# A change to a kernel

A Trainium2 kernel in Tile. Each change is traced through the code before it is run; then its result is given, and at the end why.

## The inputs

From the reference program:

~~~python
D_MODEL = 1024
BATCH = 1
SEQ = 512
DEPTH = 1
HEAD_DIM = 64
FOX_HEADS = 8
FOX_WIDTH = FOX_HEADS * HEAD_DIM
DIFF_HEADS = 4
DIFF_QK_DIM = 64
DIFF_V_DIM = 2 * DIFF_QK_DIM
DIFF_WIDTH = DIFF_HEADS * DIFF_V_DIM
MIX_WIDTH = FOX_WIDTH + DIFF_WIDTH
D_FF = ((8 * D_MODEL + 767) // 768) * 256
BLOCK_Q = 128
EPS = 1e-6
NEG_INF = -1e30
SPLIT_SIZES = (
    FOX_WIDTH,
    FOX_WIDTH,
    FOX_WIDTH,
    FOX_HEADS,
    2 * DIFF_HEADS * DIFF_QK_DIM,
    2 * DIFF_HEADS * DIFF_QK_DIM,
    DIFF_WIDTH,
)
IN_WIDTH = sum(SPLIT_SIZES)
GRID_W = 64
NA_HEADS = 8
NA_HEAD_DIM = 64
D_ATTN = NA_HEADS * NA_HEAD_DIM
NA_KH = 8
NA_KW = 16
Q_BLOCK_W = 16
K_BLOCK_W = 2 * NA_KW
N_COL_BLOCKS = GRID_W // Q_BLOCK_W
CONV_CH = 512
CONV_K = 31
D_FF_2 = 2816
FFN_CONV_K = 3
D_IN = 3 * D_ATTN + 2 * CONV_CH + 2 * D_MODEL
NEG = -1e30
_drawn_inputs = setup_inputs
def setup_inputs(seed=0):
    out = dict(first_inputs(seed))
    for name, value in second_inputs(seed + 1).items():
        if name != "x":
            out[name + "_2"] = value
    return out
def setup_inputs(seed=0):
    import zlib
    import numpy as np
    out = dict(_drawn_inputs(seed))
    spreads = {}
    factors = {'lambda_k1': 2.77,
     'lambda_q2': 2.911,
     'diff_norm_g': 4.305,
     'ffn_norm_g': 3.79,
     'b_in_2': 7.908,
     'rpb_2': 7.176,
     'conv_dw_b_2': 8.0,
     'conv_ln_g_2': 2.676,
     'conv_ln_b_2': 21.683,
     'ffn_dw_b_2': 7.623}
    for name, (base, spread) in spreads.items():
        noise = np.random.default_rng([zlib.crc32(name.encode()), seed]).standard_normal(out[name].shape)
        drawn = base * np.exp(spread * noise) if base else spread * noise
        out[name] = __import__('jax').numpy.asarray(drawn.astype(out[name].dtype))
    for name, factor in factors.items():
        out[name] = (out[name] * factor).astype(out[name].dtype)
    return out
~~~

## The kernel

This version passes the check below.

~~~python
import math
from collections import deque
from contextlib import ExitStack
import numpy as np
import concourse.bacc as bacc
import concourse.bass as bass
import concourse.tile as tile
from concourse import mybir
from concourse.bass_utils import run_bass_kernel_spmd as _run
F32 = mybir.dt.float32
F32R = mybir.dt.float32r
BF16 = mybir.dt.bfloat16
I32 = mybir.dt.int32
AF = mybir.ActivationFunctionType
ALU = mybir.AluOpType
PSUM = bass.MemoryType.PSUM
DRAM = bass.MemoryType.DRAM
P = 128
T = 512
D = 1024
KD = D // P
FF = 2816
KF = FF // P
EPS = 1e-6
NEG = -(2.0 ** 100)
LAM_INIT = 0.8 - 0.6 * math.exp(-0.3 * 0)
CONV_K = 31
CONV_B = 4
_VEC = {}
_n = 0
for _name, _cols in (
    ("gffn", 8), ("gfin", 8), ("n1", 8), ("n2", 8), ("bin", 32),
    ("cw", 4 * CONV_K), ("cb", 4), ("lg", 4), ("lb", 4), ("fw", 44 * 3), ("fb", 44),
    ("dg", 1), ("bf", 1),
):
    _VEC[_name] = (_n, _cols)
    _n += _cols
NVEC = _n
C_MASK, C_DIST, NCST = 0, 128, 640
def body(tc, A, out):
    nc = tc.nc
    act, dve, pool, pe = nc.scalar, nc.vector, nc.gpsimd, nc.tensor
    ctx = ExitStack()
    con = ctx.enter_context(tc.tile_pool(name="con", bufs=1))
    wp = ctx.enter_context(tc.tile_pool(name="wp", bufs=3))
    sm = ctx.enter_context(tc.tile_pool(name="sm", bufs=2))
    ps = ctx.enter_context(tc.tile_pool(name="ps", bufs=4, space=PSUM))
    dr = ctx.enter_context(tc.tile_pool(name="dr", bufs=2, space=DRAM))
    def bank(tag, name):
        return ps.tile([P, 512], F32, tag=tag, name=name, bufs={"A": 4, "B": 3, "C": 1}[tag])
    def four(i, name):
        return [bank(t, f"{name}{j}") for j, t in enumerate("AAAA" if i % 2 == 0 else "BBBC")]
    def copy_hi(dst, src, scale=1.0):
        act.activation(dst, src, AF.Copy, scale=scale)
    def wload(src, n, shape, pieces=1, before=None):
        raw = wp.tile([P, 1024], F32, tag="raw", name="w_raw", bufs=2)[:, :n]
        hi = wp.tile([P, 1024], F32R, tag="whi", name="w_hi")[:, :n]
        lo = wp.tile([P, 1024], F32R, tag="wlo", name="w_lo")[:, :n]
        for i in range(pieces):
            c = slice(i * n // pieces, (i + 1) * n // pieces)
            if before:
                before(i)
            nc.sync.dma_start(raw[:, c], src[:, c])
            copy_hi(hi[:, c], raw[:, c])
            dve.tensor_tensor(lo[:, c], raw[:, c], hi[:, c].bitcast(F32), ALU.subtract)
        a, b = shape
        return (hi.rearrange("p (a b) -> p a b", a=a), lo.rearrange("p (a b) -> p a b", a=a))
    steps = deque()
    last = []
    def push(unit):
        if last:
            steps.extend(last[0]["T"])
        if unit:
            steps.extend(unit["S"])
        if last:
            steps.extend(last[0]["V"])
        last[:] = [unit] if unit else []
    aside = deque()
    pace = [0.0, 0.0]
    def beside():
        pace[1] += pace[0]
        while aside and pace[1] >= 1.0:
            with tc.high_priority(offset=-800):
                aside.popleft()()
            pace[1] -= 1.0
        if not aside:
            pace[1] = 0.0
    def host(left):
        for _ in range(-(-len(steps) // left)):
            steps.popleft()()
        beside()
    def mm3(dst, wh, wl, xh, xl, first, last):
        pe.matmul(dst, wh, xh, start=first, stop=False)
        pe.matmul(dst, wh, xl, start=False, stop=False)
        pe.matmul(dst, wl, xh, start=False, stop=last)
    def rsqrt(z, n, name):
        y = sm.tile([P, 16], F32, tag="rs_y", name=f"y_{name}", bufs=6)[:, :n]
        a = sm.tile([P, 16], F32, tag="rs_a", name=f"a_{name}")[:, :n]
        dve.tensor_scalar(y.bitcast(I32), z.bitcast(I32), -0.5, float(0x5F3759DF), ALU.mult, ALU.add)
        for _ in range(3):
            dve.tensor_tensor(a, y, y, ALU.mult)
            dve.scalar_tensor_tensor(a, a, -0.5, z, ALU.mult, ALU.mult)
            dve.scalar_tensor_tensor(y, a, 1.5, y, ALU.add, ALU.mult)
        return y
    def bcast(col, name, tag="rb"):
        d = dr.tile([T], F32, tag="bc", name=f"d_{name}", bufs=4)
        b = sm.tile([P, T], F32, tag=tag, name=f"b_{name}", bufs=1 if tag == "rb" else 2)
        nc.sync.dma_start(d.rearrange("(b p) -> p b", p=P), col)
        nc.sync.dma_start(b, d.partition_broadcast(P))
        return b, d
    def spread(col, name, tag):
        t = bank(tag, f"sp_{name}")
        for b in range(4):
            pe.matmul(t[:, b * P:(b + 1) * P], col[:, b:b + 1].broadcast_to([P, P]), ident, start=True, stop=True)
        return t
    ident = con.tile([P, P], F32, name="ident")
    vec = con.tile([P, NVEC], F32, name="vec")
    xres = con.tile([P, KD + 1, T], F32, name="xres")
    at0 = [0]
    def X(k):
        return xres[:, (at0[0] + k) % 9, :]
    xh = con.tile([P, KD, T], F32R, name="xh")
    xl = con.tile([P, KD, T], F32R, name="xl")
    idb = con.tile([P, P], BF16, name="idb")
    maskb = con.tile([P, P], BF16, name="maskb")
    ones = con.tile([P, 1], F32, name="ones")
    def V(name, k=0, n=1):
        o = _VEC[name][0]
        return vec[:, o + k:o + k + n]
    g1 = con.tile([P, KD], F32, name="g1")
    nc.sync.dma_start(g1, A["g1"])
    dve.memset(ones, 1.0)
    act.activation(maskb[:, 0:1], ones, AF.Copy)
    tmp = ctx.enter_context(tc.tile_pool(name="tmp", bufs=2))
    def token_sums(src, name):
        t = bank("B", f"st_{name}")
        for b in range(4):
            pe.transpose(t[:, b * P:(b + 1) * P], src[:, b * P:(b + 1) * P], ident)
        s = sm.tile([P, 4], F32, tag="ts", name=f"ts_{name}", bufs=4)
        dve.tensor_reduce(s, t.rearrange("p (b n) -> p b n", b=4), mybir.AxisListType.X, ALU.add)
        return s
    class Stats:
        def __init__(self, name, eng=pool):
            self.name = name
            self.eng = eng
            self.acc = None
        def add(self, src, scale=1.0):
            if self.acc is None:
                self.acc = tmp.tile([P, T], F32, tag="acc", name=f"acc_{self.name}")
                act.activation(self.acc, src, AF.Square, scale=scale)
                return
            sq = tmp.tile([P, T], F32, tag="sq", name=f"sq_{self.name}")
            act.activation(sq, src, AF.Square, scale=scale)
            self.eng.tensor_tensor(self.acc, self.acc, sq, ALU.add)
        def column(self, mul=1.0 / D, eps=EPS):
            z = sm.tile([P, 4], F32, tag="z", name=f"z_{self.name}", bufs=4)
            dve.tensor_scalar(z, token_sums(self.acc, self.name), mul, eps, ALU.mult, ALU.add)
            return z
    def split(k, g):
        copy_hi(xh[:, k, :], X(k), g)
        dve.scalar_tensor_tensor(xl[:, k, :], X(k), g, xh[:, k, :].bitcast(F32), ALU.mult, ALU.subtract)
    def group_kouter(w, g, banks, order=None, idle=0, ahead=0, before=None):
        n = len(banks)
        kk = 8 // n
        order = order or range(KD // kk)
        done = 0
        for kp in order:
            if before:
                before(kp)
            wh, wl = wload(w[g, kp], 1024, (kk, n * P))
            for q in range(kk):
                k = kp * kk + q
                for j, t in enumerate(banks):
                    c = slice(j * P, (j + 1) * P)
                    mm3(t, wh[:, q, c], wl[:, q, c], xh[:, k, :], xl[:, k, :], done == 0, done == KD - 1)
                done += 1
                if done > idle:
                    host(max(1, KD + 1 - done - ahead))
    def group_tokens(w, banks, before=None, after=None):
        for kp in range(KD // 2):
            ahead = before and (lambda i: before(kp, i))
            wh, wl = wload(w[kp], 1024, (2, 512), 2 if before and kp == 0 else 1, ahead)
            for q in range(2):
                k = kp * 2 + q
                for b, t in enumerate(banks):
                    th, tl = xh[:, k, b * P:(b + 1) * P], xl[:, k, b * P:(b + 1) * P]
                    pe.matmul(t, th, wh[:, q, :], start=k == 0, stop=False)
                    pe.matmul(t, th, wl[:, q, :], start=False, stop=False)
                    pe.matmul(t, tl, wh[:, q, :], start=False, stop=k == KD - 1)
                host(KD - k)
            if after:
                after(kp)
    def block_inner(w, m, kn, oh, ol, t, per=8):
        for k0 in range(0, kn, per):
            n = min(per, kn - k0)
            wh, wl = wload(w[m, :, k0 * P:(k0 + n) * P], n * P, (n, P))
            for q in range(n):
                k = k0 + q
                mm3(t, wh[:, q, :], wl[:, q, :], oh[:, k, :], ol[:, k, :], k == 0, k == kn - 1)
    def qk_split(pair, S, K, qsrc, ksrc, bq=None, bk=None):
        for c in (0, 1):
            r = slice(64 * c, 64 * c + 64)
            o = slice(64 - 64 * c, 128 - 64 * c)
            if bq is None:
                copy_hi(S[c][r, 0, :], qsrc[r])
                pool.tensor_tensor(S[c][r, 1, :], qsrc[r], S[c][r, 0, :].bitcast(F32), ALU.subtract)
                copy_hi(K[c][r, :], ksrc[r])
                pool.tensor_tensor(K[c][o, :], ksrc[r], K[c][r, :].bitcast(F32), ALU.subtract)
            else:
                act.activation(S[c][r, 0, :], qsrc[r], AF.Identity, bias=bq[r])
                dve.scalar_tensor_tensor(S[c][r, 1, :], qsrc[r], bq[r], S[c][r, 0, :].bitcast(F32), ALU.add, ALU.subtract)
                act.activation(K[c][r, :], ksrc[r], AF.Identity, bias=bk[r])
                dve.scalar_tensor_tensor(K[c][o, :], ksrc[r], bk[r], K[c][r, :].bitcast(F32), ALU.add, ALU.subtract)
            nc.sync.dma_start(S[c][o, :, :].bitcast(F32), S[c][r, :, :].bitcast(F32))
    a1 = ExitStack()
    ap = a1.enter_context(tc.tile_pool(name="a1", bufs=1))
    at = a1.enter_context(tc.tile_pool(name="a1t", bufs=2))
    mix = ap.tile([P, KD, T], F32, name="mix")
    pth = ap.tile([P, 11, P], F32R, name="pth")
    ptl = ap.tile([P, 11, P], F32R, name="ptl")
    pool.memset(pth[:, 0, :].bitcast(F32), 0.0)
    pool.memset(ptl[:, 0, :].bitcast(F32), 0.0)
    wfl = at.tile([P, KD, 64], F32R, name="wfl", tag="bc")
    pool.memset(wfl.bitcast(F32), 0.0)
    st = Stats("n1")
    def load_x(kp, i):
        for k in ((i,) if kp == 0 else (2 * kp, 2 * kp + 1)):
            nc.sync.dma_start(X(k), A["x"][k * P:(k + 1) * P, :])
            split(k, g1[:, k:k + 1])
    def stat_x(kp):
        for k in (2 * kp, 2 * kp + 1):
            st.add(X(k))
    db = four(0, "dv")
    group_tokens(A["w_dv"], db, load_x, stat_x)
    nc.sync.dma_start(ident, A["ident"])
    wfr = ap.tile([P, KD, 8], F32, name="wfr")
    nc.sync.dma_start(vec, A["vec"])
    nc.sync.dma_start(wfr, A["w_flog"])
    cst = ap.tile([P, NCST], F32, name="cst")
    nc.sync.dma_start(cst, A["cst"])
    copy_hi(wfl[:, :, 0:8], wfr)
    dve.tensor_tensor(wfl[:, :, 32:40], wfr, wfl[:, :, 0:8].bitcast(F32), ALU.subtract)
    r1 = rsqrt(st.column(), 4, "n1")
    rb, _ = bcast(r1, "n1")
    dvh = ap.tile([P, 4, 4, P], F32R, name="dvh", tag="vh")
    dvl = ap.tile([P, 4, 4, P], F32R, name="dvl", tag="vl")
    for b in range(4):
        t = db[b].rearrange("p (h d) -> p h d", h=4)
        copy_hi(dvh[:, b], t, r1[:, b:b + 1])
        dve.scalar_tensor_tensor(dvl[:, b], t, r1[:, b:b + 1], dvh[:, b].bitcast(F32), ALU.mult, ALU.subtract)
    act.activation(idb, ident, AF.Copy)
    act.activation(maskb, cst[:, C_MASK:C_MASK + P], AF.Copy)
    OFF = (0, 128, 384, 768)
    def transposes(e):
        def some(o, items):
            t = bank("B", "ptr")
            n = len(items) * P
            for x, (i, j) in enumerate(items):
                pe.transpose(t[:, x * P:(x + 1) * P], e[:, OFF[i] + j * P:OFF[i] + (j + 1) * P], ident)
            ho = pth[:, o:o + len(items), :].rearrange("p a b -> p (a b)")
            lo = ptl[:, o:o + len(items), :].rearrange("p a b -> p (a b)")
            copy_hi(ho, t[:, :n])
            dve.tensor_tensor(lo, t[:, :n], ho.bitcast(F32), ALU.subtract)
        return [
            lambda: some(1, [(0, 0), (1, 0), (2, 0), (3, 0)]),
            lambda: some(5, [(1, 1), (2, 1), (3, 1), (3, 3)]),
            lambda: some(9, [(2, 2), (3, 2)]),
        ]
    PV = ((0, slice(1, 5), 0), (1, slice(5, 8), 128), (2, slice(9, 11), 256), (3, slice(0, 9, 8), 256))
    def values(dst, vh, vl, js, first, last):
        for j, s, t0 in PV:
            if j in js:
                o = dst[:, t0:].rearrange("p (a b) -> p a b", b=P)
                pe.matmul(o, vh(j), pth[:, s, :], start=first and j == 0, stop=False)
                pe.matmul(o, vh(j), ptl[:, s, :], start=False, stop=False)
                pe.matmul(o, vl(j), pth[:, s, :], start=False, stop=last and j == 3)
    def softmax_block(t, n, bias, p, rs):
        nm = sm.tile([P, 1], F32, tag="nm", name="nm", bufs=6)
        dve.tensor_tensor_reduce(p[:, :n], t[:, :n], bias, -0.125, 3.0e38, ALU.add, ALU.min, nm)
        act.activation(p[:, :n], p[:, :n], AF.Exp, bias=nm, scale=-1.0, accum_out=rs)
    def qk_proj(w, p, name, tag="A", **kw):
        qb, kb = bank(tag, f"{name}q{p}"), bank(tag, f"{name}k{p}")
        group_kouter(w, p, (qb, kb), **kw)
        qf = at.tile([P, T], F32, tag="qf", name=f"{name}qf{p}", bufs=1)
        kf = at.tile([P, T], F32, tag="kf", name=f"{name}kf{p}", bufs=1)
        dve.tensor_tensor(qf, qb, rb, ALU.mult)
        dve.tensor_tensor(kf, kb, rb, ALU.mult)
        S = [at.tile([P, 2, T], F32R, tag="S", name=f"{name}S{p}{c}", bufs=4) for c in (0, 1)]
        K = [at.tile([P, T], F32R, tag="K", name=f"{name}K{p}{c}", bufs=4) for c in (0, 1)]
        qk_split(p, S, K, qf, kf)
        return S, K
    def causal_scores(S, K, i, mask):
        t = bank("B", "sc")
        n = max(256, (i + 1) * P)
        q = slice(i * P, (i + 1) * P)
        pe.matmul(t[:, :n], S[:, 0, q], K[:, :n], start=True, stop=False)
        pe.matmul(t[:, :n], S[:, 1, q], K[:, :n], start=False, stop=not mask)
        if mask:
            pe.matmul(t[:, q], idb, maskb, start=False, stop=True)
        return t
    lam = sm.tile([P, 2], F32, tag="lam", name="lam", bufs=1)
    lt = sm.tile([P, 64], F32, tag="lt", name="lt", bufs=1)
    lv = sm.tile([P, 4, 64], F32, tag="lv", name="lv", bufs=1)
    nc.sync.dma_start(lv.rearrange("p a b -> p (a b)"), A["lam"].partition_broadcast(P))
    for i in (0, 1):
        a, b = lv[:, 2 * i], lv[:, 2 * i + 1]
        dve.tensor_tensor(lt, a, b, ALU.mult)
        dve.tensor_reduce(lam[:, i:i + 1], lt, mybir.AxisListType.X, ALU.add)
    act.activation(lam, lam, AF.Exp)
    nlam = sm.tile([P, 1], F32, tag="nlam", name="nlam", bufs=1)
    dve.tensor_tensor(nlam, lam[:, 1:2], lam[:, 0:1], ALU.subtract)
    dve.tensor_scalar(nlam, nlam, -LAM_INIT, None, ALU.add)
    dg2 = sm.tile([P, 1], F32, tag="dg2", name="dg2", bufs=1)
    dve.tensor_scalar(dg2, V("dg"), 1.0 - LAM_INIT, None, ALU.mult)
    def diff(h, S, K):
        slope = 2.0 ** (-8.0 * (h + 1) / 4)
        bias = at.tile([P, T], F32, tag="bc", name=f"ab{h}")
        dve.tensor_scalar(bias, cst[:, C_DIST:C_DIST + T], -8.0 * slope, None, ALU.mult)
        dve.tensor_tensor(bias[:, T - P:], bias[:, T - P:], cst[:, C_MASK:C_MASK + P], ALU.add)
        rs = sm.tile([P, 2, 4], F32, tag="drs", name=f"drs{h}")
        e = at.tile([P, 1280], F32, tag="pe", name=f"d{h}")
        bks = []
        def score(i):
            n = (i + 1) * P
            x = e[:, OFF[i]:OFF[i] + n]
            e1 = at.tile([P, T], F32, tag="pe2", name=f"d{h}{i}")
            for c, w in ((0, x), (1, e1)):
                t = causal_scores(S[c], K[c], i, False)
                softmax_block(t, n, bias[:, T - n:], w, rs[:, c, i:i + 1])
            m = sm.tile([P, 1], F32, tag="dm", name=f"dm{h}{i}", bufs=3)
            dve.reciprocal(m, rs[:, 1, i:i + 1])
            dve.scalar_tensor_tensor(m, m, nlam, rs[:, 0, i:i + 1], ALU.mult, ALU.mult)
            dve.scalar_tensor_tensor(x, e1[:, :n], m, x, ALU.mult, ALU.add)
        def value(*js):
            if 0 in js:
                bks.append(bank("C", f"do{h}"))
            o = bks[0]
            values(o, lambda j: dvh[:, j, h, :], lambda j: dvl[:, j, h, :], js, True, True)
            if 3 not in js:
                return
            sq = tmp.tile([P, T], F32, tag="sq", name=f"dsq{h}")
            act.activation(sq, o, AF.Square)
            ov = mix[:, 4 + h, :]
            act.activation(ov, o, AF.Copy)
            ts = token_sums(sq, f"d{h}")
            e2 = sm.tile([P, 4], F32, tag="e2", name=f"e2{h}")
            dve.scalar_tensor_tensor(e2, rs[:, 0, :], EPS, rs[:, 0, :], ALU.mult, ALU.mult)
            z = sm.tile([P, 4], F32, tag="z", name=f"dz{h}", bufs=4)
            dve.scalar_tensor_tensor(z, ts, 1.0 / P, e2, ALU.mult, ALU.add)
            y = rsqrt(z, 4, f"d{h}")
            yb, _ = bcast(y, f"d{h}", tag="drb")
            dve.scalar_tensor_tensor(ov, ov, dg2, yb, ALU.mult, ALU.mult)
        return {
            "S": [lambda: score(3), lambda: score(2), lambda: score(1), lambda: score(0)],
            "T": transposes(e),
            "V": [lambda: value(0), lambda: value(1, 2, 3)],
        }
    cd = dr.tile([8, T], F32, name="cd", bufs=1)
    def forget():
        fl = bank("C", "flog")
        pe.matmul(fl[0:64, :], wfl[:, 0, :], xh[:, 0, :], start=True, stop=False)
        for k in range(KD):
            pe.matmul(fl[0:8, :], wfl[:, k, 0:8], xl[:, k, :], start=False, stop=False)
            if k:
                pe.matmul(fl[0:64, :], wfl[:, k, :], xh[:, k, :], start=False, stop=k == KD - 1)
        return fl
    def gates(fl):
        nrow = [0]
        def row(name):
            nrow[0] += 1
            return at.tile([8, T], F32, tag=("pe", "pe2")[nrow[0] % 2], name=name)
        fz = row("fz")
        act.activation(fz, fl[32:40, :], AF.Copy)
        dve.tensor_tensor(fz, fl[0:8, :], fz, ALU.add)
        dve.tensor_tensor(fz, fz, rb[0:8, :], ALU.mult)
        fa, fm = row("fa"), row("fm")
        act.activation(fa, fz, AF.Abs, bias=V("bf")[0:8])
        dve.tensor_scalar(fm, fz, V("bf")[0:8], 0.0, ALU.add, ALU.min)
        act.activation(fa, fa, AF.Exp, scale=-1.0)
        act.activation(fa, fa, AF.Ln, bias=ones[0:8])
        dve.tensor_tensor(fm, fm, fa, ALU.subtract)
        cur = fm
        for s in range(9):
            d = 1 << s
            nxt = row(f"cs{s}")
            pool.tensor_copy(nxt[:, 0:d], cur[:, 0:d])
            dve.tensor_tensor(nxt[:, d:], cur[:, d:], cur[:, :T - d], ALU.add)
            cur = nxt
        nxt = row("c8")
        dve.tensor_scalar(nxt, cur, -8.0, None, ALU.mult)
        nc.sync.dma_start(cd, nxt)
    for h in range(4):
        if h == 1:
            fl = forget()
        S, K = qk_proj(A["w_dqk"], h, "d", "BAAA"[h], idle=6 if h == 1 else 0)
        push(diff(h, S, K))
        if h == 2:
            gates(fl)
    def fox(p, c, S, K, shared):
        h = 2 * p + c
        v = slice(64 * c, 64 * c + 128)
        e = at.tile([P, 1280], F32, tag="pe", name=f"p{h}")
        rs = sm.tile([P, 4], F32, tag="rsum", name=f"rs{h}")
        bc = at.tile([P, T], F32, tag="bc", name=f"bc{h}")
        nc.sync.dma_start(bc, cd[h, :].partition_broadcast(P))
        def score(*blocks):
            for i in blocks:
                t = causal_scores(S, K, i, True)
                n = (i + 1) * P
                softmax_block(t, n, bc[:, :n], e[:, OFF[i]:OFF[i] + n], rs[:, i:i + 1])
            if 0 in blocks:
                rr = sm.tile([P, 4], F32, tag="rrec", name=f"rr{h}")
                dve.reciprocal(rr, rs)
                for i in range(4):
                    x = e[:, OFF[i]:OFF[i] + (i + 1) * P]
                    dve.tensor_scalar(x, x, rr[:, i:i + 1], None, ALU.mult)
        def value(*js):
            if c == 0 and 0 in js:
                shared.append(bank("C", f"fo{p}"))
            values(shared[0], lambda j: fvh[:, j, p, v], lambda j: fvl[:, j, p, v], js, c == 0, c == 1)
            if c == 1 and 3 in js:
                act.activation(mix[:, p, :], shared[0], AF.Copy)
        return {
            "S": [lambda: score(3), lambda: score(2), lambda: score(1, 0)],
            "T": transposes(e),
            "V": [lambda: value(0), lambda: value(1, 2, 3)],
        }
    for p in range(4):
        S, K = qk_proj(A["w_fqk"], p, "f")
        if p == 0:
            vb = four(0, "fv")
            push(None)
            group_tokens(A["w_fv"], vb)
            fvh = ap.tile([P, 4, 4, 192], F32R, name="fvh", tag="vh")
            fvl = ap.tile([P, 4, 4, 192], F32R, name="fvl", tag="vl")
            for t in (fvh, fvl):
                pool.memset(t[:, :, :, 64:128].bitcast(F32), 0.0)
            for b in range(4):
                for c in (0, 1):
                    s = vb[b].rearrange("p (q c d) -> p q c d", q=4, c=2)[:, :, c, :]
                    o = slice(128 * c, 128 * c + 64)
                    copy_hi(fvh[:, b, :, o], s, r1[:, b:b + 1])
                    dve.scalar_tensor_tensor(fvl[:, b, :, o], s, r1[:, b:b + 1], fvh[:, b, :, o].bitcast(F32), ALU.mult, ALU.subtract)
        shared = []
        for c in (0, 1):
            push(fox(p, c, S[c], K[c], shared))
    push(None)
    def split_mix(kp):
        for k in (2 * kp, 2 * kp + 1):
            copy_hi(xh[:, k, :], mix[:, k, :])
            dve.tensor_tensor(xl[:, k, :], mix[:, k, :], xh[:, k, :].bitcast(F32), ALU.subtract)
    def residual(m, t):
        dve.tensor_tensor(X(m), t, X(m), ALU.add)
    def rows_cols(t):
        return t.rearrange("p (r g c) -> p r g c", g=4, c=16)
    def cols_rows(t):
        return t.rearrange("p (g r c) -> p r g c", g=4, c=16)
    st = Stats("ffn")
    ob = four(0, "wo")
    group_kouter(A["w_out_a"], 0, ob, order=(2, 3, 0, 1), ahead=2, before=split_mix)
    for m in range(4):
        residual(m, ob[m])
        st.add(X(m))
    for m in range(4, 8):
        t = bank("BBBC"[m - 4], f"wo{m}")
        block_inner(A["w_out_b"], m - 4, KD, xh, xl, t)
        residual(m, t)
        st.add(X(m))
    a1.close()
    for m in range(8):
        split(m, V("gffn", m))
    def ffn_pools():
        f = ExitStack()
        fp = f.enter_context(tc.tile_pool(name="ff", bufs=1))
        ft = f.enter_context(tc.tile_pool(name="fft", bufs=2))
        hh = fp.tile([P, KF, T], F32R, name="hh")
        hl = fp.tile([P, KF, T], F32R, name="hl")
        return f, ft, hh, hl
    f1, ft, hh, hl = ffn_pools()
    r = None
    for g in range(KF // 2):
        bk = four(g, f"g{g}")
        group_kouter(A["w_gu"], g, bk)
        if r is None:
            r = rsqrt(st.column(), 4, "ffn")
            rb, _ = bcast(r, "ffn")
        for j in (0, 1):
            k = 2 * g + j
            gt = ft.tile([P, T], F32, tag="gt", name=f"gt{k}")
            ut = ft.tile([P, T], F32, tag="ut", name=f"ut{k}")
            dve.tensor_tensor(gt, bk[j], rb, ALU.mult)
            act.activation(gt, gt, AF.Silu)
            dve.tensor_tensor(ut, bk[2 + j], gt, ALU.mult)
            pool.tensor_tensor(ut, ut, rb, ALU.mult)
            copy_hi(hh[:, k, :], ut)
            pool.tensor_tensor(hl[:, k, :], ut, hh[:, k, :].bitcast(F32), ALU.subtract)
    gg = sm.tile([P, 8], F32, tag="gg", name="gg", bufs=1)
    dve.tensor_tensor(gg, V("gfin", 0, 8), V("n1", 0, 8), ALU.mult)
    st, st2 = Stats("fin"), Stats("n1b")
    for m in range(8):
        t = bank("AAAABBBC"[m], f"wd{m}")
        block_inner(A["w_down"], m, KF, hh, hl, t)
        at0[0] = 0
        old = X(m)
        at0[0] = 8
        dve.tensor_tensor(cols_rows(X(m)), rows_cols(t), rows_cols(old), ALU.add)
        st.add(X(m))
        st2.add(X(m), V("gfin", m))
        split(m, gg[:, m:m + 1])
    f1.close()
    b2 = ExitStack()
    bp = b2.enter_context(tc.tile_pool(name="b2", bufs=1))
    n2 = ExitStack()
    np_ = n2.enter_context(tc.tile_pool(name="na", bufs=1))
    at = n2.enter_context(tc.tile_pool(name="nat", bufs=2))
    u = bp.tile([P, CONV_B, T], F32, name="u")
    cu = bp.tile([P, CONV_B, T], F32, name="cu")
    cv = bp.tile([P, 2, T], F32, name="cv")
    seen = np_.tile([P, 2, 256], F32, name="seen")
    nc.sync.dma_start(seen.rearrange("p a b -> p (a b)"), A["seen"])
    bv = np_.tile([P, 512], F32, name="bv")
    nc.sync.dma_start(bv, A["bv"].partition_broadcast(P))
    vb = four(0, "nv")
    group_tokens(A["w_nv"], vb)
    zf = st.column()
    ra = rsqrt(zf, 4, "fin")
    z2 = st2.column(eps=0.0)
    dve.tensor_tensor(z2, z2, ra, ALU.mult)
    dve.tensor_tensor(z2, z2, ra, ALU.mult)
    dve.tensor_scalar(z2, z2, EPS, None, ALU.add)
    rn = rsqrt(z2, 4, "n1b")
    f2 = sm.tile([P, 4], F32, tag="f2", name="f2", bufs=1)
    dve.tensor_tensor(f2, rn, ra, ALU.mult)
    f2b, _ = bcast(f2, "f2")
    rab, _ = bcast(ra, "ra", tag="drb")
    nvh = bp.tile([P, 4, 4, 192], F32R, name="nvh", tag="vh")
    nvl = bp.tile([P, 4, 4, 192], F32R, name="nvl", tag="vl")
    for t in (nvh, nvl):
        pool.memset(t[:, :, :, 64:128].bitcast(F32), 0.0)
    for g in range(4):
        vf = at.tile([P, T], F32, tag="qf", name=f"vf{g}", bufs=1)
        dve.scalar_tensor_tensor(vf, vb[g], f2[:, g:g + 1], bv, ALU.mult, ALU.add)
        for c in (0, 1):
            s = vf.rearrange("p (q c d) -> p q c d", q=4, c=2)[:, :, c, :]
            o = slice(128 * c, 128 * c + 64)
            copy_hi(nvh[:, g, :, o], s)
            pool.tensor_tensor(nvl[:, g, :, o], s, nvh[:, g, :, o].bitcast(F32), ALU.subtract)
    def glu(p, banks, **kw):
        ca, cb = banks
        group_kouter(A["w_cab"], p, (ca, cb), **kw)
        ta = at.tile([P, T], F32, tag="qf", name=f"ta{p}", bufs=1)
        tb = at.tile([P, T], F32, tag="kf", name=f"tb{p}", bufs=1)
        dve.tensor_tensor(rows_cols(ta), cols_rows(ca), cols_rows(f2b), ALU.mult)
        dve.tensor_tensor(rows_cols(tb), cols_rows(cb), cols_rows(f2b), ALU.mult)
        act.activation(tb, tb, AF.Sigmoid, bias=V("bin", 12 + p))
        dve.scalar_tensor_tensor(u[:, p, :], ta, V("bin", 8 + p), tb, ALU.add, ALU.mult)
        aside.append(lambda: dve.tensor_scalar(cu[:, p, :], u[:, p, :], V("cw", p * CONV_K + 15), V("cb", p), ALU.mult, ALU.add))
        for j in range(CONV_K):
            if j != 15:
                aside.append(lambda j=j: tap(p, j))
    def tap(p, j):
        x = j - 15
        o = slice(max(0, -x), T - max(0, x))
        i = slice(max(0, x), T - max(0, -x))
        w = V("cw", p * CONV_K + j)
        if j % 4:
            dve.scalar_tensor_tensor(cu[:, p, o], u[:, p, i], w, cu[:, p, o], ALU.mult, ALU.add)
        elif j == 0:
            pool.memset(cv[:, p % 2, 0:15], 0.0)
            act.activation(cv[:, p % 2, o], u[:, p, i], AF.Copy, scale=w)
        else:
            t = tmp.tile([P, T], F32, tag="sq", name=f"tap{p}_{j}")
            pool.tensor_scalar(t[:, o], u[:, p, i], w, 0.0, ALU.mult, ALU.add)
            pool.tensor_tensor(cv[:, p % 2, o], cv[:, p % 2, o], t[:, o], ALU.add)
            if j == 28:
                pool.tensor_tensor(cu[:, p, :], cu[:, p, :], cv[:, p % 2, :], ALU.add)
    na_ = bp.tile([P, 2, 4, T], F32R, name="na_", tag="na")
    nah, nal = na_[:, 0], na_[:, 1]
    def to_blocks(dst, src):
        d = dst.rearrange("p (n c) -> p n c", c=16)
        s = src.rearrange("p (n c) -> p n c", c=16)
        yield d[:, :, 0:8], s[:, :, 0:8]
        yield d[:, 8:32, 8:16], s[:, 0:24, 8:16]
        yield d[:, 0:8, 8:16], s[:, 24:32, 8:16]
    def nqk(p, banks, **kw):
        qb, kb = banks
        group_kouter(A["w_nqk"], p, (qb, kb), **kw)
        qf = at.tile([P, T], F32, tag="qf", name=f"nqf{p}", bufs=1)
        kf = at.tile([P, T], F32, tag="kf", name=f"nkf{p}", bufs=1)
        for (d, a), (_, m) in zip(to_blocks(qf, qb), to_blocks(qf, f2b)):
            dve.tensor_tensor(d, a, m, ALU.mult)
        dve.tensor_tensor(kf, kb, f2b, ALU.mult)
        S = [at.tile([P, 2, T], F32R, tag="S", name=f"nS{p}{c}", bufs=3) for c in (0, 1)]
        K = [at.tile([P, T], F32R, tag="K", name=f"nK{p}{c}", bufs=3) for c in (0, 1)]
        qk_split(p, S, K, qf, kf, V("bin", p), V("bin", 4 + p))
        return S, K
    def neighbours(p, c, S, K, shared):
        h = 2 * p + c
        v = slice(64 * c, 64 * c + 128)
        rs = sm.tile([P, 4], F32, tag="rsum", name=f"nrs{h}")
        e = at.tile([P, 4, 256], F32, tag="pe", name=f"ne{h}")
        nb = at.tile([P, 2, 256], F32, tag="nb", name=f"nb{h}")
        nc.sync.dma_start(nb, A["rpb"][h])
        pool.tensor_scalar(nb, nb, 8.0, 0.0, ALU.mult, ALU.add)
        pool.tensor_tensor(nb, nb, seen, ALU.add)
        parts = {}
        def score(half):
            t = bank("B", "nsc")
            for x in (0, 1):
                b = 2 * half + x
                tt = t[:, x * 256:(x + 1) * 256]
                if b == 0:
                    keys = K.rearrange("p (g n) -> p g n", g=4)[:, 0:4:3, :]
                    tt = tt.rearrange("p (g n) -> p g n", g=2)
                else:
                    keys = K[:, (b - 1) * P:(b + 1) * P]
                q = slice(b * P, (b + 1) * P)
                pe.matmul(tt, S[:, 0, q], keys, start=True, stop=False)
                pe.matmul(tt, S[:, 1, q], keys, start=False, stop=True)
            for x in (0, 1):
                b = 2 * half + x
                softmax_block(t[:, x * 256:(x + 1) * 256], 256, nb[:, 1 if b == 0 else 0, :], e[:, b, :], rs[:, b:b + 1])
            if half:
                rr = sm.tile([P, 4], F32, tag="rrec", name=f"nrr{h}")
                dve.reciprocal(rr, rs)
                for b in range(4):
                    dve.tensor_scalar(e[:, b, :], e[:, b, :], rr[:, b:b + 1], None, ALU.mult)
        def turn(par):
            order = ((0, 0, 1, 0), (1, 1, 0, 1))[par]
            t = bank("B", "nptr")
            for b in range(4):
                pe.transpose(t[:, b * P:(b + 1) * P], e[:, b, order[b] * P:(order[b] + 1) * P], ident)
            th = at.tile([P, 4, P], F32R, tag=f"th{par}", name=f"nth{h}{par}", bufs=1)
            tl = at.tile([P, 4, P], F32R, tag=f"tl{par}", name=f"ntl{h}{par}", bufs=1)
            tf = t.rearrange("p (a b) -> p a b", a=4)
            copy_hi(th, tf)
            dve.tensor_tensor(tl, tf, th.bitcast(F32), ALU.subtract)
            parts[par] = (th, tl)
        def value(par):
            if c == 0 and par == 0:
                shared.append(bank("C", f"no{p}"))
            o = shared[0]
            th, tl = parts[par]
            for g, bl in (((0, slice(0, 2)), (2, slice(2, 4))), ((1, slice(1, 3)), (3, slice(0, 4, 3))))[par]:
                d = o.rearrange("p (a b) -> p a b", a=4)[:, bl, :]
                pe.matmul(d, nvh[:, g, p, v], th[:, bl, :], start=c == 0 and g == 0, stop=False)
                pe.matmul(d, nvh[:, g, p, v], tl[:, bl, :], start=False, stop=False)
                pe.matmul(d, nvl[:, g, p, v], th[:, bl, :], start=False, stop=c == 1 and g == 3)
            if c == 1 and par == 1:
                for (a, dh), (_, dl) in zip(to_blocks(o, nah[:, p, :]), to_blocks(o, nal[:, p, :])):
                    copy_hi(dh, a)
                    dve.tensor_tensor(dl, a, dh.bitcast(F32), ALU.subtract)
        return {
            "S": [lambda: score(0), lambda: score(1)],
            "T": [lambda: turn(0), lambda: turn(1)],
            "V": [lambda: value(0), lambda: value(1)],
        }
    for n, item in enumerate("c0 c1 q0 c2 c3 q1 q2 q3".split()):
        pace[0] = 0.75
        p = int(item[1])
        banks = [bank(t, f"{item}{x}") for x, t in enumerate(("BB", "BC")[n] if n < 2 else "AA")]
        if item[0] == "c":
            glu(p, banks)
            continue
        S, K = nqk(p, banks)
        shared = []
        for c in (0, 1):
            push(neighbours(p, c, S[c], K[c], shared))
    push(None)
    pace[0] = 2
    ga = four(0, "ga")
    group_kouter(A["w_ga"], 0, ga)
    n2.close()
    mp = ExitStack()
    mpool = mp.enter_context(tc.tile_pool(name="mg", bufs=1))
    m1 = mpool.tile([P, KD, T], F32, name="m1")
    m2 = mpool.tile([P, KD, T], F32, name="m2")
    def gate(dst, t, bias):
        dve.tensor_tensor(dst, t, f2b, ALU.mult)
        act.activation(dst, dst, AF.Sigmoid, bias=bias)
    for m in range(4):
        gate(m1[:, m, :], ga[m], V("bin", 16 + m))
    ga = four(1, "ga")
    group_kouter(A["w_ga"], 1, ga)
    for m in range(4):
        gate(m1[:, 4 + m, :], ga[m], V("bin", 20 + m))
    def branch(w, oh, ol, after):
        for m2_ in range(4):
            wh, wl = wload(w[m2_], 1024, (8, P))
            for x in (0, 1):
                m = 2 * m2_ + x
                t = bank("A", "br")
                for k in range(4):
                    mm3(t, wh[:, x * 4 + k, :], wl[:, x * 4 + k, :], oh[:, k, :], ol[:, k, :], k == 0, k == 3)
                after(m, t)
                beside()
    branch(A["w_na"], nah, nal, lambda m, t: dve.tensor_tensor(m1[:, m, :], m1[:, m, :], t, ALU.mult))
    ch = bp.tile([P, 4, T], F32R, name="ch", tag="vh")
    cl = bp.tile([P, 4, T], F32R, name="cl", tag="vl")
    def layer_norm():
        sacc = tmp.tile([P, T], F32, tag="acc", name="lnacc")
        pool.tensor_tensor(sacc, cu[:, 0, :], cu[:, 1, :], ALU.add)
        for p in (2, 3):
            pool.tensor_tensor(sacc, sacc, cu[:, p, :], ALU.add)
        mu = sm.tile([P, 4], F32, tag="z", name="mu", bufs=4)
        dve.tensor_scalar(mu, token_sums(sacc, "mu"), 1.0 / 512, None, ALU.mult)
        mub = spread(mu, "mu", "B")
        stn = Stats("ln", dve)
        for p in range(CONV_B):
            dve.tensor_tensor(cu[:, p, :], cu[:, p, :], mub, ALU.subtract)
            stn.add(cu[:, p, :])
        rl = rsqrt(stn.column(1.0 / 512), 4, "ln")
        rlb = spread(rl, "ln", "B")
        for p in range(CONV_B):
            dve.tensor_tensor(cu[:, p, :], cu[:, p, :], rlb, ALU.mult)
            act.activation(cols_rows(u[:, p, :]), rows_cols(cu[:, p, :]), AF.Silu, bias=V("lb", p), scale=V("lg", p))
            copy_hi(ch[:, p, :], u[:, p, :])
            dve.tensor_tensor(cl[:, p, :], u[:, p, :], ch[:, p, :].bitcast(F32), ALU.subtract)
    for g in (0, 1):
        pace[0] = 3
        gb = four(1 - g, "gb")
        group_kouter(A["w_gb"], g, gb)
        for m in range(4):
            gate(m2[:, 4 * g + m, :], gb[m], V("bin", 24 + 4 * g + m))
        if g == 0:
            while aside:
                aside.popleft()()
            layer_norm()
    def merge(m, t):
        dve.tensor_tensor(m2[:, m, :], m2[:, m, :], t, ALU.mult)
        dve.tensor_tensor(m2[:, m, :], m2[:, m, :], m1[:, m, :], ALU.add)
        copy_hi(xh[:, m, :], m2[:, m, :])
        pool.tensor_tensor(xl[:, m, :], m2[:, m, :], xh[:, m, :].bitcast(F32), ALU.subtract)
    for k in range(KD):
        dve.scalar_tensor_tensor(X(k), X(k), V("gfin", k), rab, ALU.mult, ALU.mult)
    branch(A["w_cv"], ch, cl, merge)
    st = Stats("n2")
    ob = four(0, "xo")
    group_kouter(A["w_out2_a"], 0, ob)
    def after(m, t):
        at0[0] = 8
        old = X(m)
        at0[0] = 7
        dve.tensor_tensor(rows_cols(X(m)), cols_rows(t), cols_rows(old), ALU.add)
        st.add(X(m))
    for m in range(4):
        after(m, ob[m])
    for m in range(4, 8):
        t = bank("BBBC"[m - 4], f"xo{m}")
        block_inner(A["w_out2_b"], m - 4, KD, xh, xl, t)
        after(m, t)
    for m in range(8):
        split(m, V("n2", m))
    mp.close()
    b2.close()
    f1, ft, hh, hl = ffn_pools()
    r = None
    for g in range(KF // 2):
        bk = four(g, f"v{g}")
        group_kouter(A["w_up"], g, bk)
        if r is None:
            r = rsqrt(st.column(), 4, "n2")
            rb, _ = bcast(r, "n2")
        for j in (0, 1):
            k = 2 * g + j
            cv = []
            for x, blk in ((0, k), (1, KF + k)):
                s = ft.tile([P, T], F32, tag=f"cs{x}", name=f"cs{x}{k}")
                d = ft.tile([P, T], F32, tag=f"cd{x}", name=f"cd{x}{k}")
                dve.tensor_tensor(s, bk[2 * x + j], rb, ALU.mult)
                dve.tensor_scalar(d, s, V("fw", blk * 3 + 1), V("fb", blk), ALU.mult, ALU.add)
                dve.scalar_tensor_tensor(d[:, 1:], s[:, :T - 1], V("fw", blk * 3), d[:, 1:], ALU.mult, ALU.add)
                dve.scalar_tensor_tensor(d[:, :T - 1], s[:, 1:], V("fw", blk * 3 + 2), d[:, :T - 1], ALU.mult, ALU.add)
                cv.append(d)
            act.activation(cv[0], cv[0], AF.Gelu)
            pool.tensor_tensor(cv[0], cv[0], cv[1], ALU.mult)
            copy_hi(hh[:, k, :], cv[0])
            pool.tensor_tensor(hl[:, k, :], cv[0], hh[:, k, :].bitcast(F32), ALU.subtract)
    gain = [tmp.tile([P, T], F32, tag="acc", name=f"gain{x}") for x in (0, 1)]
    for x in (0, 1):
        nc.sync.dma_start(gain[x], A["nf"][x * T:(x + 1) * T].partition_broadcast(P))
    fin = [bank(t, f"fin{n}") for n, t in enumerate("AAAABBBC")]
    def part(b, x, k, wh, wl):
        t = fin[2 * b + x]
        c = slice(b * P, (b + 1) * P)
        th, tl = hh[:, k, c], hl[:, k, c]
        pe.matmul(t, th, wh[:, x, :], start=k == 0, stop=False)
        pe.matmul(t, th, wl[:, x, :], start=False, stop=False)
        pe.matmul(t, tl, wh[:, x, :], start=False, stop=k == KF - 1)
    for k in range(KF - 3):
        w = wload(A["w_down2"][k], 1024, (2, 512))
        for b in range(4):
            for x in (0, 1):
                part(b, x, k, *w)
        if 1 <= k <= KD:
            for b in range(4):
                c = slice(((k - 1) % 4) * P, ((k - 1) % 4 + 1) * P)
                pe.matmul(fin[2 * b + (k - 1) // 4][:, c], X(k - 1)[:, b * P:(b + 1) * P], ident, start=False, stop=False)
    ws = [wload(A["w_down2"][k], 1024, (2, 512)) for k in range(KF - 3, KF)]
    at0[0] = 0
    for b in range(4):
        ss = sm.tile([P, 2], F32, tag="ss", name=f"ss{b}")
        for x in (0, 1):
            for n, w in enumerate(ws):
                part(b, x, KF - 3 + n, *w)
            sq = tmp.tile([P, T], F32, tag="sq", name=f"sqf{b}{x}")
            act.activation(sq, fin[2 * b + x], AF.Square, accum_out=ss[:, x:x + 1])
        z = sm.tile([P, 4], F32, tag="z", name=f"z_nf{b}", bufs=4)[:, 0:1]
        dve.tensor_tensor(z, ss[:, 0:1], ss[:, 1:2], ALU.add)
        dve.tensor_scalar(z, z, 1.0 / D, EPS, ALU.mult, ALU.add)
        r = rsqrt(z, 1, f"nf{b}")
        for x in (0, 1):
            o = X(2 * b + x)
            dve.scalar_tensor_tensor(o, fin[2 * b + x], r, gain[x], ALU.mult, ALU.mult)
            nc.sync.dma_start(out[b * P:(b + 1) * P, x * T:(x + 1) * T], o)
    f1.close()
    ctx.close()
def _groups(w, n):
    k, m = w.shape
    kk = 8 // n
    w = w.reshape(n, kk, P, m // (P * n), P * n)
    return np.ascontiguousarray(w.transpose(3, 0, 2, 1, 4).reshape(m // (P * n), n, P, 1024))
def _blocks(w):
    k, m = w.shape
    return np.ascontiguousarray(w.reshape(k // P, P, m // P, P).transpose(2, 1, 0, 3).reshape(m // P, P, k))
def _two(b):
    n, p, k = b.shape
    return np.ascontiguousarray(b.reshape(n // 2, 2, p, k).transpose(0, 2, 1, 3).reshape(n // 2, p, 2 * k))
def _tokens(w):
    return np.ascontiguousarray(w.reshape(4, 2, P, 512).transpose(0, 2, 1, 3).reshape(4, P, 1024))
def _cols(v):
    return np.asarray(v).reshape(-1, P).T
def _pairs(a, b, w):
    n = a.stop - a.start
    k = w.shape[0]
    x = np.stack([w[:, a].reshape(k, n // P, P), w[:, b].reshape(k, n // P, P)], axis=2)
    return x.reshape(k, 2 * n)
def _quads(a, b):
    k, n = a.shape
    x = np.stack([a.reshape(k, n // 256, 256), b.reshape(k, n // 256, 256)], axis=2)
    return x.reshape(k, 2 * n)
def _neighbour_index():
    q = np.arange(P)
    r, cl = q[:, None] // 16, q[:, None] % 16
    key = np.arange(256)
    kr = (key[None, :] % P) // 16
    kcl = (key[None, :] // P) * 16 + key[None, :] % 16
    row = kr - r + 7
    seen = np.zeros((P, 2, 256), bool)
    col = np.zeros((P, 2, 256), np.int64)
    d = kcl - np.where(cl < 8, cl + 8, cl - 8)
    seen[:, 0] = (d >= 0) & (d < 16)
    col[:, 0] = d + 7
    c = np.where(cl < 8, cl, cl + 48)
    kc = np.where(kcl < 16, kcl, kcl + 32)
    seen[:, 1] = (cl < 8) == (kcl < 16)
    col[:, 1] = kc - c + 15
    row = np.broadcast_to(row[:, None, :], seen.shape)
    return np.where(seen, row, 0), np.where(seen, col, 0), seen
def _constants():
    c = np.zeros((P, NCST), np.float32)
    i = np.arange(P)
    c[:, C_MASK:C_MASK + P] = np.where(i[None, :] > i[:, None], NEG, 0.0)
    c[:, C_DIST:C_DIST + T] = i[:, None] - (np.arange(T)[None, :] - (T - P))
    return c
def _arrays(x):
    f = {k: np.asarray(v, dtype=None) for k, v in x.items()}
    a = {}
    a["x"] = np.ascontiguousarray(f["x"][0].T)
    w = f["w_in"][0]
    a["w_fqk"] = _groups(_pairs(slice(0, 512), slice(512, 1024), w), 2)
    a["w_fv"] = _tokens(w[:, 1024:1536])
    a["w_flog"] = np.ascontiguousarray(w[:, 1536:1544].reshape(KD, P, 8).transpose(1, 0, 2))
    a["w_dqk"] = _groups(_pairs(slice(1544, 2056), slice(2056, 2568), w), 2)
    a["w_dv"] = _tokens(w[:, 2568:3080])
    a["w_out_a"] = _groups(f["w_out"][0][:, :512], 4)
    a["w_out_b"] = _blocks(f["w_out"][0][:, 512:])
    a["w_gu"] = _groups(_quads(f["w_gate"][0], f["w_up"][0]), 4)
    a["w_down"] = _blocks(f["w_down"][0])
    w = f["w_in_2"][0]
    a["w_nqk"] = _groups(_pairs(slice(0, 512), slice(512, 1024), w), 2)
    a["w_nv"] = _tokens(w[:, 1024:1536])
    a["w_cab"] = _groups(_pairs(slice(1536, 2048), slice(2048, 2560), w), 2)
    a["w_ga"] = _groups(w[:, 2560:3584], 4)
    a["w_gb"] = _groups(w[:, 3584:4608], 4)
    a["w_na"] = _two(_blocks(f["w_na_out_2"][0]))
    a["w_cv"] = _two(_blocks(f["w_conv_out_2"][0]))
    a["w_out2_a"] = _groups(f["w_out_2"][0][:, :512], 4)
    a["w_out2_b"] = _blocks(f["w_out_2"][0][:, 512:])
    a["w_up"] = _groups(_quads(f["w_up_2"][0][:, :FF], f["w_up_2"][0][:, FF:]), 4)
    a["w_down2"] = np.ascontiguousarray(f["w_down_2"][0].reshape(KF, P, D))
    vec = np.zeros((P, NVEC), np.float32)
    def put(name, v):
        o, n = _VEC[name]
        vec[:, o:o + n] = v
    a["g1"] = np.ascontiguousarray(_cols(f["mix_norm_g"]))
    for name, key in (("gffn", "ffn_norm_g"), ("gfin", "final_norm_g"), ("n1", "norm1_g_2"), ("n2", "norm2_g_2")):
        put(name, _cols(f[key]))
    b = f["b_in_2"][0]
    put("bin", _cols(np.concatenate([b[:1024], b[1536:]])))
    a["bv"] = np.ascontiguousarray(b[1024:1536])
    put("cw", f["conv_dw_w_2"][0].T.reshape(4, P, CONV_K).transpose(1, 0, 2).reshape(P, -1))
    put("cb", _cols(f["conv_dw_b_2"]))
    put("lg", _cols(f["conv_ln_g_2"]))
    put("lb", _cols(f["conv_ln_b_2"]))
    put("fw", f["ffn_dw_w_2"][0].T.reshape(44, P, 3).transpose(1, 0, 2).reshape(P, -1))
    put("fb", _cols(f["ffn_dw_b_2"]))
    put("dg", f["diff_norm_g"][0][:, None])
    o, _ = _VEC["bf"]
    vec[0:8, o] = f["b_forget"][0]
    lam = np.concatenate([f[k][0] for k in ("lambda_q1", "lambda_k1", "lambda_q2", "lambda_k2")])
    a["lam"] = lam
    a["nf"] = np.ascontiguousarray(f["norm_f_g_2"].reshape(-1))
    a["vec"] = vec
    a["cst"] = _constants()
    a["ident"] = np.eye(P, dtype=np.float32)
    row, col, seen = _neighbour_index()
    a["seen"] = np.where(seen, 0.0, NEG).astype(np.float32).reshape(P, 512)
    g = f["rpb_2"][0][:, row, col]
    a["rpb"] = np.ascontiguousarray(np.where(seen, g, np.float32(0.0)))
    return a
def kernel(**inputs):
    nc = bacc.Bacc("TRN2", target_bir_lowering=False, num_devices=1)
    arrays = {f"in_{k}_dram": v for k, v in _arrays(inputs).items()}
    A = {
        k[3:-5]: nc.dram_tensor(k, v.shape, mybir.dt.from_np(v.dtype), kind="ExternalInput").ap()
        for k, v in arrays.items()
    }
    out = nc.dram_tensor("out_0_dram", (T, D), F32, kind="ExternalOutput").ap()
    with tile.TileContext(nc) as tc:
        body(tc, A, out)
    r = _run(nc, [arrays], core_ids=[0])
    return np.asarray(r.results[0]["out_0_dram"]).reshape(1, T, D)
~~~

## The check

Each version is built for the chip and then run in the instruction-level simulator with its race detector on. The run must end, and the outputs must be finite and agree with the reference within bounds. A version can fail by a data race, a semaphore race, a deadlock, NaN or inf, wrong values, a read of memory that it has not written, or a refusal by the build. The simulator fills memory that was never written with NaN and refuses most reads of bytes that still belong to an earlier tile. Tile gives a tile its slot at its first write; tiles of one tag take their slots in the order in which the code first writes them, while other ready work may be reordered; a deadlock over slots is found when the kernel is built.

## Change 1, to the kernel above

~~~diff
--- before.py
+++ after.py
@@ -203,9 +203,9 @@
             o = slice(64 - 64 * c, 128 - 64 * c)
             if bq is None:
                 copy_hi(S[c][r, 0, :], qsrc[r])
-                pool.tensor_tensor(S[c][r, 1, :], qsrc[r], S[c][r, 0, :].bitcast(F32), ALU.subtract)
+                dve.tensor_tensor(S[c][r, 1, :], qsrc[r], S[c][r, 0, :].bitcast(F32), ALU.subtract)
                 copy_hi(K[c][r, :], ksrc[r])
-                pool.tensor_tensor(K[c][o, :], ksrc[r], K[c][r, :].bitcast(F32), ALU.subtract)
+                dve.tensor_tensor(K[c][o, :], ksrc[r], K[c][r, :].bitcast(F32), ALU.subtract)
             else:
                 act.activation(S[c][r, 0, :], qsrc[r], AF.Identity, bias=bq[r])
                 dve.scalar_tensor_tensor(S[c][r, 1, :], qsrc[r], bq[r], S[c][r, 0, :].bitcast(F32), ALU.add, ALU.subtract)
@@ -457,7 +457,7 @@
         return t.rearrange("p (g r c) -> p r g c", g=4, c=16)
     st = Stats("ffn")
     ob = four(0, "wo")
-    group_kouter(A["w_out_a"], 0, ob, order=(2, 3, 0, 1), ahead=2, before=split_mix)
+    group_kouter(A["w_out_a"], 0, ob, order=(2, 3, 0, 1), ahead=1, before=split_mix)
     for m in range(4):
         residual(m, ob[m])
         st.add(X(m))
@@ -538,7 +538,7 @@
     for t in (nvh, nvl):
         pool.memset(t[:, :, :, 64:128].bitcast(F32), 0.0)
     for g in range(4):
-        vf = at.tile([P, T], F32, tag="qf", name=f"vf{g}", bufs=1)
+        vf = at.tile([P, T], F32, tag="kf" if g % 2 else "qf", name=f"vf{g}", bufs=1)
         dve.scalar_tensor_tensor(vf, vb[g], f2[:, g:g + 1], bv, ALU.mult, ALU.add)
         for c in (0, 1):
             s = vf.rearrange("p (q c d) -> p q c d", q=4, c=2)[:, :, c, :]
~~~

### Trace

1. Hunks in order.
 - `qk_split`, branch `bq is None`: two subtracts move from `pool` to `dve`. They write `S[c][r, 1, :]` and `K[c][o, :]` (tags "S", "K") and read `qf`/`kf` and the F32R halves.
 - `group_kouter(A["w_out_a"], ...)`: `ahead=2` becomes `ahead=1`. This touches only how `host` spreads `steps` over the eight k trips; the buffers behind it include `mix`, `xh`, `xl`, `pth`, `ptl`, and banks "B" and "C".
 - `vf`: odd g takes tag "kf" instead of "qf", each `bufs=1`, [128, 512] F32, in pool "nat".

2. Hunk one, operands. Are the two SBUF inputs in one quadrant? For `K[c][o, :]` the inputs are `ksrc[r]` and `K[c][r, :]`, both starting at 64c. The output starts at 64 - 64c, with 64 partitions. The Trainium skill's VectorE page names two SBUF inputs that start in different quadrants as the hang condition; here both inputs start at 0 or both at 64. All operands are F32 or F32R in SBUF, and `copy_hi` into the S and K halves is traced just before each subtract, so the bytes read have a writer. The S to `[o]` DMA follows in trace order and Tile orders it by the tile dependency. Legal and ordered.

3. Hunk two. How many steps are queued at this call? `qk_proj(A["w_fqk"], 3, "f")` runs with `ahead=0`; its last trip has `max(1, 9 - 8) = 1`, so it empties `steps`, leaving `last = [fox(2,1)]`.
 - `push(fox(3,0))`: T(2,1) 3, S(3,0) 3, V(2,1) 2, making 8.
 - `push(fox(3,1))`: T(3,0) 3, S(3,1) 3, V(3,0) 2, making 16.
 - `push(None)`: T(3,1) 3, V(3,1) 2, making 21.

4. Who writes `mix`? `value` runs `act.activation(mix[:, p, :], shared[0], AF.Copy)` only when `c == 1 and 3 in js`. So `mix[:, 2, :]` is written by step 8 and `mix[:, 3, :]` by step 21, the very last. `mix[:, 4..7, :]` came from `diff`, and `mix[:, 0..1, :]` from earlier heads, all drained.

5. The passing schedule, `ahead=2`, left = max(1, 7 - done). Trips 1 to 6: left 6, 5, 4, 3, 2, 1; popped 4, 4, 4, 3, 3, 3; remaining 17, 13, 9, 6, 3, 0. Before trip 7 the order (2, 3, 0, 1) reaches kp = 1, and `before(1)` finds all 21 steps issued.

6. The changed schedule, left = max(1, 8 - done).
 - done 1: ceil(21/7) = 3, remaining 18.
 - done 2: ceil(18/6) = 3, remaining 15.
 - done 3: 3, remaining 12.
 - done 4: 3, remaining 9.
 - done 5: 3, remaining 6.
 - done 6: ceil(6/2) = 3, remaining 3.
 - Then kp = 1 calls `split_mix(1)`, with three steps outstanding: the last transposes of fox(3,1), `value(0)` and `value(1, 2, 3)`.

7. What does `split_mix(1)` read? For k = 2: `mix[:, 2, :]`, written by step 8 during trip 3, fine. For k = 3: `copy_hi(xh[:, 3, :], mix[:, 3, :])` and the `dve.tensor_tensor` subtract. The copy to `mix[:, 3, :]` is traced only in trip 7's `host(1)`, after the read. Could anything else have written these bytes? `mix` comes from `ap.tile([P, KD, T], ...)`, `bufs=1`, and its only writers are `mix[:, 4 + h, :]` and `mix[:, p, :]`. Could scheduling put the write first? Dependencies follow traced order, so the later write waits on the earlier read. The read meets bytes that were never written, on every schedule.

8. Consequence: `xh[:, 3, :]` and `xl[:, 3, :]` take NaN fill, and the k = 3 matmuls would carry it into all four `ob` banks. Earlier kp are unaffected: kp = 0 reads heads finished long before.

9. Hunk three. Does tag "kf" exist in "nat" already? `tb` and `kf` in `glu` and `nqk` use it with the same shape and `bufs=1`, so the pool does not grow. g = 0, 2 use qf and g = 1, 3 use kf; vf2 waits for vf0's readers (`copy_hi` and the pool subtract), vf3 for vf1's. These readers need only `nvh` and `nvl`, whose tiles already exist. Later `ta0` and `tb0` follow vf2 and vf3 in code order. No cycle.

10. Weighing: hunks one and three hold. Hunk two makes `split_mix(1)` read `mix[:, 3, :]` one trip before its only write, certain on any schedule. The forecast is a read of never-written memory; NaN downstream would be its consequence.

Verdict before the run: it reads memory that it has not written, or goes out of bounds (chance of passing: 3 in 100).

### Result

The version read memory that it had not written, or went out of bounds.

~~~text
RuntimeError: Attempt to read data for sbuf tensor mix_90 (id: 15) accessed memory that's uninitialized
~~~

## Trying a fix

Steps 6 and 7 found this fault. The message's `mix_90` (id: 15) is the SBUF tile `mix`; `split_mix(1)` reads `mix[:, 3, :]` while three of 21 steps remain. The lead must cover both k of kp = 1, so only the `ahead=1` line needs undoing.

~~~diff
--- before.py
+++ after.py
@@ -458,5 +458,5 @@
     st = Stats("ffn")
     ob = four(0, "wo")
-    group_kouter(A["w_out_a"], 0, ob, order=(2, 3, 0, 1), ahead=1, before=split_mix)
+    group_kouter(A["w_out_a"], 0, ob, order=(2, 3, 0, 1), ahead=2, before=split_mix)
     for m in range(4):
         residual(m, ob[m])
~~~

With `ahead=2` the six trips before kp = 1 pop 4, 4, 4, 3, 3 and 3 steps, all 21, so the write of `mix[:, 3, :]` is traced before its read. The `dve` subtracts and the alternating `vf` tags stay. The run stopped before it could vouch for `vf`, but "kf" already exists at that size with one buffer and its readers wait on nothing later. Subtract inputs share a start quadrant. A hidden second fault looks unlikely. Chance of passing: 96 in 100.

The patched version passed the check.

The run confirms that restoring `ahead=2` cures the fault, and that the `dve` subtracts and the alternating `vf` tags pass beside it; no run tested either hunk alone, and the patched version was not run on a chip. The patch gives up the even pacing of three closures per trip. The order is that of the kernel before the change, no more. No other `group_kouter` call passes `before`, so no second place needs mending.

## Why change 1 failed

A read must be traced after its producer, because Tile takes dependencies from traced order. The rule comes from the code; before the change `ahead=2` protected these lines together with `order=(2, 3, 0, 1)`, which puts kp = 1 last. By the code a chip would be harmed too (not run): `xh[:, 3, :]` and `xl[:, 3, :]` would be built from leftover SBUF bytes, and the last head pair's values would never enter the projection.

The trace in hindsight. The forecast was right. Step 6 decided it, with step 7 naming the slice, and both hold against the code. The NaN spread of step 8 was not reached, since the simulator stopped at the read. No second fault was forecast, and none showed once the first was gone. The `dve` subtracts of step 2 and the `vf` tags of step 9 stand in the patched version, which passed, so the simulator accepts them together.

To carry over. When a change alters how deferred closures are paced over loop trips, count the closures issued before each trip whose `before` hook reads their results, and check that the last producer is traced before its first reader.
